# A change to a kernel

A Trainium2 kernel in Tile. Each change is traced through the code before it is run; then its result is given, and at the end why.

## The inputs

From the reference program:

~~~python
D_MODEL = 2048
BATCH = 1
SEQ = 256
DEPTH = 1
RMS_EPS = 1e-6
RWKV_WIDTH = D_MODEL // 2
RWKV_HEAD = 64
RWKV_HEADS = RWKV_WIDTH // RWKV_HEAD
DECAY_RANK = 64
AAA_RANK = 64
GATE_RANK = 160
RWKV_GN_EPS = 64e-5
S5_WIDTH = D_MODEL // 2
S5_GROUP = 16
S5_GROUPS = S5_WIDTH // S5_GROUP
S5_STATE = 64
DT_MIN = 1e-3
DT_MAX = 1e-1
N_GROUPS = 4
EXPERTS_PER_GROUP = 8
N_EXPERTS = N_GROUPS * EXPERTS_PER_GROUP
TOP_K_INNER = 2
D_EXPERT = D_MODEL // 4
RWKV_SPLITS = [RWKV_WIDTH, 2 * RWKV_WIDTH, 3 * RWKV_WIDTH, 3 * RWKV_WIDTH + DECAY_RANK, 3 * RWKV_WIDTH + DECAY_RANK + AAA_RANK]
RWKV_COLS = 3 * RWKV_WIDTH + DECAY_RANK + AAA_RANK + GATE_RANK
IN_SPLITS = [RWKV_COLS, RWKV_COLS + S5_WIDTH, RWKV_COLS + S5_WIDTH + D_MODEL]
IN_COLS = RWKV_COLS + S5_WIDTH + 2 * D_MODEL
kernel_name = "hybrid_rwkv7_s5_hmoe_block"
~~~

The reference program's inputs, by name, type and shape:

~~~text
x: float32 [1, 256, 2048]
norm_mix_g: float32 [1, 2048]
w_in: float32 [1, 2048, 8480]
rwkv_mu: float32 [1, 3360]
rwkv_w0: float32 [1, 1024]
rwkv_w_up: float32 [1, 64, 1024]
rwkv_a0: float32 [1, 1024]
rwkv_a_up: float32 [1, 64, 1024]
rwkv_g_up: float32 [1, 160, 1024]
rwkv_k_k: float32 [1, 1024]
rwkv_k_a: float32 [1, 1024]
rwkv_r_k: float32 [1, 16, 64]
rwkv_ln_w: float32 [1, 1024]
rwkv_ln_b: float32 [1, 1024]
rwkv_w_out: float32 [1, 1024, 2048]
s5_lam_re: float32 [1, 64, 64]
s5_lam_im: float32 [1, 64, 64]
s5_log_step: float32 [1, 64]
s5_b_re: float32 [1, 64, 64, 16]
s5_b_im: float32 [1, 64, 64, 16]
s5_c_re: float32 [1, 64, 16, 64]
s5_c_im: float32 [1, 64, 16, 64]
s5_d: float32 [1, 1024]
s5_w_glu_v: float32 [1, 1024, 2048]
s5_w_glu_g: float32 [1, 1024, 2048]
w_out: float32 [1, 2048, 2048]
norm_ffn_g: float32 [1, 2048]
router_group_w: float32 [1, 2048, 4]
router_group_b: float32 [1, 4]
router_expert_w: float32 [1, 2048, 32]
router_expert_b: float32 [1, 32]
moe_w_gate: float32 [1, 32, 2048, 512]
moe_w_up: float32 [1, 32, 2048, 512]
moe_w_down: float32 [1, 32, 512, 2048]
norm_final_g: float32 [2048]
~~~

## The kernel

This version passes the check below. Parts that the changes do not touch are left out, as marked.

~~~python
import math
from contextlib import ExitStack
import concourse.bass as bass
import concourse.tile as tile
from concourse import mybir
from concourse.masks import make_identity
from concourse._compat import with_exitstack
F32 = mybir.dt.float32
F32R = mybir.dt.float32r
I32 = mybir.dt.int32
AF = mybir.ActivationFunctionType
OP = mybir.AluOpType
AX = mybir.AxisListType
PSUM = bass.MemoryType.PSUM
DRAM = bass.MemoryType.DRAM
T = 256
D = 2048
W = 1024
NE = 32
CAP = 64
RMS_EPS = 1e-6
GN_EPS = 64e-5
C0 = math.exp(-0.5)
MAGIC = 12582912.0
TWO_PI = 2.0 * math.pi
DBG = None
PC = {}
# ... lines 28 to 32 left out
NPC = _o
class Timeline:
    LAT = 0.12
    def __init__(self):
        self.clk = dict.fromkeys(("pe", "dve", "act", "pool", "dma"), 0.0)
        self.wr, self.rd = {}, {}
    def _cells(self, ap):
        row, n = ap.ap[0]
        row = row or 1 << 30
        p, c = divmod(ap.offset, row)
        ext = sum(st * (k - 1) for st, k in ap.ap[1:])
        nm = ap.tensor.name
        if nm not in self.wr:
            self.wr[nm], self.rd[nm] = {}, {}
        return nm, [(q, x) for q in range(p // 32, (p + n - 1) // 32 + 1) for x in range(c // 32, (c + ext) // 32 + 1)]
    def late(self, aps, d):
        for ap in aps:
            nm, cells = self._cells(ap)
            w = self.wr[nm]
            w.update((x, (w[x][0] + d, "dma")) for x in cells)
    def run(self, eng, cost, outs, ins, after=0.0, own=0.0):
        t = max(self.clk[eng], after)
        reads = [self._cells(a) for a in ins]
        writes = [self._cells(a) for a in outs]
        for nm, cells in reads:
            w = self.wr[nm]
            t = max([t] + [w[x][0] + (own if w[x][1] == eng else self.LAT) for x in cells if x in w])
        for nm, cells in writes:
            for d in (self.wr[nm], self.rd[nm]):
                t = max([t] + [d[x][0] + self.LAT for x in cells if x in d and d[x][1] != eng])
        end = t + cost
        for nm, cells in writes:
            self.wr[nm].update(dict.fromkeys(cells, (end, eng)))
        for nm, cells in reads:
            self.rd[nm].update(dict.fromkeys(cells, (end, eng)))
        self.clk[eng] = end
        return end
    def ready(self, *aps):
        t = 0.0
        for ap in aps:
            nm, cells = self._cells(ap)
            w = self.wr[nm]
            t = max([t] + [w[x][0] + self.LAT for x in cells if x in w])
        return t
class Paced:
    def __init__(self, eng, kind, tl):
        self._e, self._k, self._tl = eng, kind, tl
        self.after = 0.0
    def __getattr__(self, name):
        f = getattr(self._e, name)
        def g(*a, **k):
            aps = [x for x in a if hasattr(x, "tensor")]
            outs = [k[n] for n in ("out", "accum_out") if k.get(n) is not None]
            if not (a and "out" in k):
                outs.append(aps.pop(0)) if "out" not in k else None
            ins = aps + [x for n, x in k.items() if n not in ("out", "accum_out") and hasattr(x, "tensor")]
            n = 1
            for d in outs[-1].shape[1:]:
                n *= d
            own = 0.0
            if self._k == "pe":
                if name == "transpose":
                    c = 0.85e-3 * n
                else:
                    r, w = k["rhs"], k["lhsT"]
                    c = 0.42e-3 * n if r.dtype == F32R else 1.68e-3 * max(n, 64)
                    if w.shape[1] <= 64:
                        c *= 0.5 if w.shape[1] == 64 else 0.3
            elif self._k == "act":
                c = 0.2 + n * 0.84e-3
            elif name == "dma_start":
                c = 1.0
            else:
                fast = name in ("tensor_scalar", "tensor_copy", "memset")
                c = 0.07 + n * (0.52e-3 if fast else 6.3e-3 if name == "reciprocal" else 1.04e-3)
                own = 0.1
            self._tl.run(self._k, c, outs, ins, self.after, own)
# ... lines 110 to 113 left out
_BLOCKS = (["u%d" % j for j in range(8)] + ["lora", "xg"] + [c + str(j) for c in "rkv" for j in range(8)] +
           ["ga%d" % j for j in range(16)] + ["gb%d" % j for j in range(16)])
@with_exitstack
def hybrid_block(ctx: ExitStack, tc: tile.TileContext, x, win, win32, par, lora, gup, sb, sc, wglu, wro, wout,
# ... lines 118 to 120 left out
    cp = ctx.enter_context(tc.tile_pool(name="cp", bufs=1))
    ar = ctx.enter_context(tc.tile_pool(name="ar", bufs=1))
    psA = ctx.enter_context(ExitStack())
    pm = psA.enter_context(tc.tile_pool(name="pm", bufs=1, space=PSUM))
    sf = psA.enter_context(tc.tile_pool(name="sf", bufs=1))
    sw = psA.enter_context(tc.tile_pool(name="sw", bufs=1))
    pools = [sf]
    dr = ctx.enter_context(tc.tile_pool(name="dr", bufs=1, space=DRAM))
    cnt = [0]
    NA, NB, NW = 16, 4, 2
    live = [0]
    def dbg(name, ap, shape):
        if DBG is not None:
            DBG(nc, name, ap, shape)
    def slot(name, dtype=F32):
        cnt[0] += 1
        live[0] += 1
        assert live[0] <= NA, name
        dbg("alloc", f"{name}_{cnt[0]}", None)
        return ar.tile([128, 2048], dtype, tag="a", bufs=NA, name=f"{name}_{cnt[0]}")
    def half(name, dtype=F32):
        cnt[0] += 1
        return ar.tile([128, 1024], dtype, tag="b", bufs=NB + 1, name=f"{name}_{cnt[0]}")
    def free(n=1):
        live[0] -= n
    def room(n):
        return live[0] + n <= NA
    def stile(shape, tag, bufs=2, dtype=F32):
        cnt[0] += 1
        return pools[0].tile(shape, dtype, tag=tag, bufs=bufs, name=f"{tag}_{cnt[0]}")
    tl = Timeline()
    clk = tl.clk
# ... lines 153 to 157 left out
    SEGS = (blocks("u", 8) + ["lora", "xg", "w32"], rkv(0), blocks("gb", 16), rkv(1), blocks("ga", 16),
# ... lines 159 to 175 left out
    class Experts:
        def __init__(self):
            self.n = self.pos = self.spare = 0
            self.t = {}
        def issue(self, upto=10 ** 6, spare=0):
            while self.n < min(upto, len(etiles)) and room(1 + spare):
                t = slot("wt")
                k, src = etiles[self.n]
                nc.sync.dma_start(t.rearrange("p (k c) -> p k c", k=k) if k > 1 else t, src)
                self.t[self.n] = t
                self.n += 1
        def next(self):
            self.issue(self.pos + 1)
            self.pos += 1
            return self.t.pop(self.pos - 1)
        def done(self, n):
            free(n)
            self.issue(spare=self.spare)
    xw = Experts()
    class Halves:
        def __init__(self):
            self.pos = self.nd = self.nh = 0
            self.raw, self.hi, self.lo = {}, {}, {}
            self.there, self.free, self.end = [], [], {}
        def load(self, upto):
            while self.nd < min(upto, len(halves)):
                src, w = halves[self.nd]
                t = half("wr")
                d = t[:, :w] if len(src.shape) == 2 else t.rearrange("p (k c) -> p k c", k=2)
                nc.sync.dma_start(d, src)
                self.raw[self.nd] = t
                clk["dma"] = max(clk["dma"], self.free[self.nd - NB] if self.nd >= NB else 8.0) + 1.5
                self.there.append(clk["dma"] + 2.0)
                self.nd += 1
        def make(self, n, tag):
            w = halves[n][1]
            t = sw.tile([128, 1024], F32R, tag=tag, bufs=NW + 1, name=f"{tag}{n}")
            if w < 1024:
                pool.memset(t[:, w:w + 128].bitcast(F32), 0.0)
            return t, w
        def next(self):
            i = self.pos
            self.end[i - 1] = clk["pe"]
            while self.nh < min(i + NW + 1, len(halves)):
                n = self.nh
                self.load(n + NB)
                raw = self.raw.pop(n)
                act.after = dve.after = max(self.end.get(n - NW - 1, 0.0), self.there[n])
                t, w = self.make(n, "wh")
                act.copy(t[:, :w], raw[:, :w])
                self.hi[n] = t
                t, w = self.make(n, "wl")
                dve.tensor_tensor(t[:, :w], raw[:, :w], self.hi[n].bitcast(F32)[:, :w], op=OP.subtract)
                act.after = dve.after = 0.0
                self.lo[n] = t
                self.free.append(clk["dve"])
                self.nh += 1
            self.pos += 1
            return self.hi.pop(i), self.lo.pop(i)
    def split(hi, lo, src):
        act.copy(hi, src)
        dve.tensor_tensor(lo, src, hi.bitcast(F32), op=OP.subtract)
    hv = Halves()
    def mm3(ps, w, a, start, stop):
        for i, (x_, y_) in enumerate(((0, 0), (0, 1), (1, 0))):
            pe.matmul(ps, lhsT=w[x_], rhs=a[y_], start=start and i == 0, stop=stop and i == 2)
# ... lines 242 to 245 left out
    prm = cp.tile([128, NPC], F32, name="prm")
    nc.gpsimd.dma_start(prm, par)
    def P(n, j=0, w=1):
        return prm[:, PC[n] + j:PC[n] + j + w]
    ident = cp.tile([128, 128], F32, name="ident")
    make_identity(nc, ident)
    jp = half("jp")[:, :128]
    pool.iota(jp, pattern=[[1, 128]], base=0, channel_multiplier=-1, allow_small_or_imprecise_dtypes=True)
    iot = cp.tile([128, T], F32, name="iot")
    pool.iota(iot, pattern=[[1, T]], base=0, channel_multiplier=0, allow_small_or_imprecise_dtypes=True)
    mask = cp.tile([128, 2, 128], F32, name="mask")
    dve.tensor_scalar(mask[:, 0], jp, 0.0, None, op0=OP.is_gt)
    dve.tensor_scalar(mask[:, 1], jp, 0.0, None, op0=OP.is_ge)
    bones = cp.tile([128, 128], F32, name="bones")
    dve.memset(bones, 0.0)
    dve.memset(bones[:64, :64], 1.0)
    dve.memset(bones[64:, 64:], 1.0)
    bmean = cp.tile([128, 128], F32, name="bmean")
    dve.tensor_scalar(bmean, bones, 1.0 / 64, None, op0=OP.mult)
    hsel = cp.tile([128, 4, 8], F32, name="hsel")
    dve.memset(hsel, 0.0)
# ... lines 267 to 269 left out
    hsel_t = cp.tile([8, 4, 128], F32, name="hsel_t")
    cst = cp.tile([128, 8], F32, name="cst")
    for i, v in enumerate((RMS_EPS, GN_EPS, MAGIC, math.pi / 2, 1.0)):
        dve.memset(cst[:, i:i + 1], v)
    c_rms, c_gn, c_magic, c_hpi = (cst[:, i:i + 1] for i in range(4))
    dvd = cp.tile([128, 64], F32, name="dvd")
    om_mu = dvd[:, 0:27]
    dve.tensor_scalar(om_mu, P("mu", 0, 27), -1.0, 1.0, op0=OP.mult, op1=OP.add)
    om_ka = dvd[:, 32:40]
    dve.tensor_scalar(om_ka, P("ka", 0, 8), -1.0, 1.0, op0=OP.mult, op1=OP.add)
    def pmm():
        cnt[0] += 1
        return pm.tile([128, 512], F32, tag="mm", bufs=2, name=f"mm_{cnt[0]}")
    def ps5():
        cnt[0] += 1
        return pm.tile([128, 512], F32, tag="s5", bufs=2, name=f"s5_{cnt[0]}")
    def psd():
        cnt[0] += 1
        return pm.tile([128, 512], F32, tag="sd", bufs=4, name=f"sd_{cnt[0]}")
    hT = [[slot("hT", F32R) for _ in range(2)] for _ in range(2)]
    def hk(k):
        return [t[k // 8][:, (k % 8) * 256:(k % 8 + 1) * 256] for t in hT]
    ps = psd()
    for b in range(4):
        pe.transpose(ps[:8, b * 128:(b + 1) * 128], hsel[:, b], ident)
    dve.tensor_copy(hsel_t.rearrange("p a b -> p (a b)"), ps[:8])
    def rstd(ss, eps_ap, scale):
        r = stile([128, 1], "rs", 4)
        act.activation(r, ss, AF.Sqrt, bias=eps_ap, scale=scale)
        dve.reciprocal(r, r)
        return r
    xs, rr = [], []
    for i in range(2):
        sq = slot("sq")
        ss = stile([128, 1], "ss", 4)
        act.activation(sq, xt[i], AF.Square, accum_out=ss)
        xs.append(sq)
        rr.append(ss)
    for i in range(2):
        r = rstd(rr[i], c_rms, 1.0 / D)
        for g in range(4):
            cs = slice(g * 512, (g + 1) * 512)
            dve.tensor_scalar(xs[i][:, cs], xt[i][:, cs], r, None, op0=OP.mult)
    hr = slot("hr")
    for g in range(4):
        for i in range(2):
            ps = psd()
            for j in range(4):
                pe.transpose(ps[:, j * 128:(j + 1) * 128], xs[i][:, (4 * g + j) * 128:(4 * g + j + 1) * 128], ident)
            w_ = hr[:, (g % 2 * 2 + i) * 512:(g % 2 * 2 + i + 1) * 512].rearrange("p (j t) -> p j t", j=4)
            dve.tensor_mul(w_, ps.rearrange("p (j t) -> p j t", j=4),
                           P("mixg", 4 * g, 4)[:, :, None].to_broadcast([128, 4, 128]))
            o = 4 * g % 8 * T
            hi, lo = (t[g // 2][:, o:o + 4 * T].rearrange("p (j t) -> p j t", j=4)[:, :, i * 128:(i + 1) * 128]
# ... lines 324 to 327 left out
    done = set()
    def proj(ncol=128):
        ps = pmm()
        if ncol == 32:
            w = hv.next()
            for k in range(16):
                mm3(ps[:, :T], [t[:, k * 32:k * 32 + 128] for t in w], hk(k), k == 0, k == 15)
                if k == 7:
                    yield
            return ps
        yield from block([hk(k) for k in range(16)], ps)
        return ps
    def block(acts, ps):
        n = len(acts)
        for k in range(n):
            if k % 8 == 0:
                w = hv.next()
            mm3(ps[:, :T], [t[:, k % 8 * 128:k % 8 * 128 + 128] for t in w], acts[k], k == 0, k == n - 1)
            if k % 4 == 3 and k < n - 1:
                yield
    St = {}
    def s5():
# ... lines 350 to 384 left out
        dve.tensor_mul(c["ki"], c["sn"], lre)
        dve.tensor_mul(c["t2"], c["cs"], lim)
        dve.tensor_sub(c["ki"], c["ki"], c["t2"])
        dve.tensor_mul(c["ki"], c["ki"], c["t0"])
# ... lines 389 to 414 left out
        def load_b(kb):
            Bt[kb] = stile([128, 2, 128], "Bt")
            pool.dma_start(Bt[kb], sb[:, kb * 256:(kb + 1) * 256].rearrange("p (a m) -> p a m", a=2))
        load_b(0)
        def tables(q):
            E = stile([128, 3, T], "E", 3)
# ... lines 421 to 434 left out
        def u_of(kb):
            return St["u"][:, kb * T:(kb + 1) * T]
        def bu_of(q):
            kb, qi = divmod(q, 4)
            bu = ps5()
            if qi == 0 and kb < 7:
                load_b(kb + 1)
            for a in range(2):
                pe.matmul(bu[:, a * T:(a + 1) * T], lhsT=Bt[kb][32 * qi:32 * qi + 32, a],
                          rhs=u_of(kb)[32 * qi:32 * qi + 32], start=True, stop=True)
            return bu
        def out_of(q, pA, pB, yp):
            qi = q % 4
            for i, (cv, r) in enumerate(((CRv, pA[:, :T]), (CRv, pB[:, T:]), (CINv, pB[:, :T]), (CINv, pA[:, T:]))):
                pe.matmul(yp[32 * qi:32 * qi + 32, :T], lhsT=cv[:, q], rhs=r, start=(i == 0), stop=(i == 3))
        def skip_of(kb, yp):
            dve.scalar_tensor_tensor(u_of(kb), u_of(kb), P("sd", kb), yp[:, :T], op0=OP.mult, op1=OP.add)
        Es, tabs = {}, []
        def start_table(q):
            g = tables(q)
            Es[q] = next(g)
            tabs.append(g)
        def step_tables():
            for g in list(tabs):
                try:
                    next(g)
                except StopIteration:
                    tabs.remove(g)
        start_table(0)
        start_table(1)
        while tabs:
            yield
            step_tables()
        while ("u", 0) not in done:
            yield "wait"
        bus = {0: bu_of(0)}
        prods, yps = {}, {}
        for q in range(32):
            yield bus[q], Es[q]
            step_tables()
            if q + 2 < 32:
                start_table(q + 2)
            E, bu = Es.pop(q), bus.pop(q)
            wv = stile([128, 4 * T], "V")
            V1, V2 = wv[:, 0:2 * T], wv[:, 2 * T:]
            b3 = bu.rearrange("p (a t) -> p a t", a=2)
            dve.tensor_mul(V1.rearrange("p (a t) -> p a t", a=2), b3, E[:, 0:1].to_broadcast([128, 2, T]))
            dve.tensor_mul(V2.rearrange("p (a t) -> p a t", a=2), b3, E[:, 1:3])
            if q > 4 and q % 4 == 1:
                skip_of(q // 4 - 1, yps.pop(q // 4 - 1))
            yield prods[q - 1] if q else 0
            step_tables()
            if q:
                if (q - 1) % 4 == 0:
                    yps[(q - 1) // 4] = ps5()
                out_of(q - 1, *prods.pop(q - 1), yps[(q - 1) // 4])
            if q + 1 < 32:
                while ("u", (q + 1) // 4) not in done:
                    yield "wait"
                bus[q + 1] = bu_of(q + 1)
            dve.tensor_sub(V1[:, :T], V1[:, :T], V2[:, T:])
            dve.tensor_sub(V1[:, T:], V1[:, T:], V2[:, :T])
            rho = c["rho"][:, q:q + 1].to_broadcast([128, T])
            dve.tensor_tensor_scan(V2[:, :T], rho, V1[:, :T], 0.0, op0=OP.mult, op1=OP.add)
            dve.tensor_tensor_scan(V2[:, T:], rho, V1[:, T:], 0.0, op0=OP.mult, op1=OP.add)
            yield 0
            step_tables()
            z3 = V2.rearrange("p (a t) -> p a t", a=2)
            dve.tensor_mul(V1.rearrange("p (a t) -> p a t", a=2), z3, E[:, 0:1].to_broadcast([128, 2, T]))
            dve.tensor_mul(z3, z3, E[:, 1:3])
            prods[q] = (V1, V2)
        yield prods[31]
        out_of(31, *prods.pop(31), yps[7])
        free()
        skip_of(7, yps.pop(7))
        for i in range(2):
            hs = slice(i * 1024, (i + 1) * 1024)
            act.activation(St["u"][:, hs], St["u"][:, hs], AF.Gelu_apprx_tanh)
            yield 0
        done.add("z")
    def rwkv(hf):
        while ("v", hf) not in done:
            yield "wait"
        while not room(5):
            yield "wait"
        B4 = range(4)
        lor = slot("lor")[:, :1024]
        pool.dma_start(lor, lora)
        RK, VB = St["rk", hf], St["vb", hf]
        r_, k_ = RK[:, :1024], RK[:, 1024:]
        v_, bo = VB[:, :1024], VB[:, 1024:]
        col = lambda n, b: P(n, 4 * hf + b)
        blk = lambda ap, b: ap[:, b * T:(b + 1) * T]
        bcol = lambda b: slice((4 * hf + b) * 128, (4 * hf + b + 1) * 128)
        KS = slot("KS")
        k1, k2 = KS[:, :1024], KS[:, 1024:]
        for b in B4:
            act.activation(blk(k1, b), blk(k_, b), AF.Square, scale=col("kk", b))
        yield k1
        pn = psd()
        for b in B4:
            pe.matmul(pn[:8, :T], lhsT=hsel[:, b], rhs=blk(k1, b), start=(b == 0), stop=(b == 3))
        nrm = stile([8, T], "nrm", 1)
        dve.tensor_scalar(nrm, pn[:8, :T], 1e-24, None, op0=OP.max)
        act.activation(nrm, nrm, AF.Sqrt)
        dve.reciprocal(nrm, nrm)
        yield nrm, lor
        SA = slot("SA")
        s_, a_ = SA[:, :1024], SA[:, 1024:]
        for b in B4:
            for i, (dst, bias) in enumerate(((s_, "w0"), (a_, "a0"))):
                ps = psd()
                pe.matmul(ps[:, :T], lhsT=lor[64 * i:64 * i + 64, bcol(b)], rhs=St["lw"][64 * i:64 * i + 64, :],
                          start=True, stop=True)
                act.activation(blk(dst, b), ps[:, :T], AF.Sigmoid, bias=col(bias, b))
            ps = psd()
            pe.matmul(ps[:, :T], lhsT=hsel_t[:, b], rhs=nrm, start=True, stop=True)
            dve.scalar_tensor_tensor(blk(k1, b), blk(k_, b), col("kk", b), ps[:, :T], op0=OP.mult, op1=OP.mult)
            yield 0
        free()
        PI = slot("PI")
        PP, IP = (PI[:, i * 1024:(i + 1) * 1024].rearrange("p (m t) -> p m t", m=8) for i in range(2))
        ones = cst[:, 4:5].to_broadcast([128, 128])
        for m in range(8):
            dve.tensor_tensor_scan(IP[:, m], ones, s_[:, m * 128:(m + 1) * 128], 0.0, op0=OP.mult, op1=OP.add)
        fac = stile([128, 4], "fac")
        mid = stile([128, 8, 1], "mid")
        IP4 = IP.rearrange("p (b c) t -> p b c t", c=2)
        dve.tensor_copy(mid, IP[:, :, 63:64])
        dve.tensor_sub(fac, IP4[:, :, 0, 127], IP4[:, :, 0, 63])
        dve.tensor_add(fac, fac, IP4[:, :, 1, 63])
        dve.tensor_sub(IP, IP, mid.to_broadcast([128, 8, 128]))
        act.activation(PP, IP, AF.Exp, scale=-C0)
        act.activation(IP, IP, AF.Exp, scale=C0)
        sfac = stile([128, 4], "sfac")
        act.activation(sfac, fac, AF.Exp, scale=-C0)
        act.activation(mid, mid, AF.Exp, scale=C0)
        for b in B4:
            act.activation(blk(k2, b), blk(a_, b), AF.Identity, scale=col("ka", b),
                           bias=om_ka[:, 4 * hf + b:4 * hf + b + 1])
        yield k2
        AR = slot("AR")
        ar4 = AR.rearrange("p (m a t) -> p m a t", m=8, a=2)
        m8 = lambda ap: ap.rearrange("p (m t) -> p m t", m=8)
        BK = slot("BK")
        dve.tensor_mul(a_, k1, a_)
        yield 0
        dve.scalar_tensor_tensor(ar4[:, :, 0, 1:], m8(k1)[:, :, 1:], -1.0, PP[:, :, :127], op0=OP.mult, op1=OP.mult)
        dve.scalar_tensor_tensor(ar4[:, :, 0, 0:1], m8(k1)[:, :, 0:1], -1.0, mid, op0=OP.mult, op1=OP.mult)
        yield 0
        dve.tensor_mul(m8(BK[:, :1024]), m8(a_), IP)
        yield 0
        dve.tensor_mul(k1, k_, k2)
        yield 0
        dve.tensor_mul(m8(BK[:, 1024:]), m8(k1), IP)
        yield 0
        dve.tensor_mul(ar4[:, :, 1], m8(r_), PP)
        yield 0
        dve.tensor_mul(s_, r_, k1)
        free(3)
        yield BK
        TM = slot("TM")
        for i, (src, c) in enumerate(((v_, 0), (v_, 1), (BK[:, :1024], 0), (BK[:, 1024:], 0))):
            ps = psd()
            for b in B4:
                pe.transpose(ps[:, b * 128:(b + 1) * 128], src[:, b * T + c * 128:b * T + c * 128 + 128], ident)
            act.copy(TM[:, i * 512:(i + 1) * 512], ps)
            yield 0
        VT = [TM[:, 0:512], TM[:, 512:1024]]
        BT, KT = TM[:, 1024:1536], TM[:, 1536:2048]
        for b in B4:
            rkb = stile([128, 128], "rkb")
            dve.tensor_scalar(rkb, bones, col("rk", b), None, op0=OP.mult)
            ps = psd()
            pe.matmul(ps[:, :T], lhsT=rkb, rhs=blk(s_, b), start=True, stop=True)
            dve.tensor_mul(blk(bo, b), blk(v_, b), ps[:, :T])
            yield 0
        free()
        while not room(3):
            yield "wait"
        psc = [psd(), psd()]
        for p_ in psc:
            dve.memset(p_, 0.0)
        def score(o, b, c, hp, ki, a):
            pr = slice(64 * hp, 64 * hp + 64)
            lh = BK[pr, ki * 1024 + (2 * b + c) * 128:ki * 1024 + (2 * b + c + 1) * 128]
            rh = ar4[pr, 2 * b + c, a]
            pe.matmul(psc[hp][0:64, o:o + 128], lhsT=lh[:, 0:64], rhs=rh, start=True, stop=True)
            pe.matmul(psc[hp][64:128, o + 64:o + 128], lhsT=lh[:, 64:128], rhs=rh[:, 64:128], start=True, stop=True)
        def masked(dst, hp, mk):
            dve.tensor_mul(dst.rearrange("p (x t) -> p x t", x=4), psc[hp].rearrange("p (x t) -> p x t", x=4),
                           mask[:, mk:mk + 1].to_broadcast([128, 4, 128]))
        def strict(dst, ki, c):
            for b in B4:
                for hp in range(2):
                    score(b * 128, b, c, hp, ki, 0)
            for hp in range(2):
                masked(dst[:, hp * 512:(hp + 1) * 512], hp, 0)
            yield 0
        def upto(dst, c):
            for bh in range(2):
                for b2 in range(2):
                    for ki in range(2):
                        for hp in range(2):
                            score((2 * b2 + ki) * 128, 2 * bh + b2, c, hp, ki, 1)
                for hp in range(2):
                    masked(dst[:, (hp * 2 + bh) * 512:(hp * 2 + bh + 1) * 512], hp, 1)
                yield 0
        AB = slot("AB")
        for c in range(2):
            yield from strict(AB[:, c * 1024:(c + 1) * 1024], 0, c)
        ad = dr.tile([16, 4, 32, 32], F32, tag="ad", bufs=2, name=f"ad{hf}")
        td = dr.tile([64, 1024], F32, tag="td", bufs=2, name=f"td{hf}")
        ab3 = AB.rearrange("p (m t) -> p m t", m=16)
        for bb in range(4):
            pr = slice(32 * bb, 32 * bb + 32)
            pool.dma_start(ad[:, bb].rearrange("m s t -> s m t"), ab3[pr, :, 32 * bb:32 * bb + 32])
        ts_ = slot("ts")
        A_, TT = ts_[:64, :1024], ts_[:64, 1024:]
        pool.dma_start(A_, ad.rearrange("m b s t -> (m b) (s t)"))
        dve.memset(TT, 0.0)
        dve.memset(TT[:, 0:1024:33], 1.0)
        tm = v_[:64]
        yield A_
        A3 = A_.rearrange("p (s t) -> p s t", s=32)
        T3 = TT.rearrange("p (s t) -> p s t", s=32)
        for s in range(31):
            n, w = s + 1, 31 - s
            tv = tm[:, :n * w].rearrange("p (a b) -> p a b", a=n)
            dve.tensor_mul(tv, A3[:, s:s + 1, s + 1:].to_broadcast([64, n, w]),
                           T3[:, 0:n, s:s + 1].to_broadcast([64, n, w]))
            dve.tensor_add(T3[:, 0:n, s + 1:], T3[:, 0:n, s + 1:], tv)
            yield 0
# ... lines 668 to 671 left out
        TL = ug[:, 1536:].rearrange("p (m t) -> p m t", m=16)
# ... lines 673 to 675 left out
        YY = v_
        pool.memset(Sb, 0.0)
        yield 0
        for c in range(2):
            m_of = lambda h: (c * 2 + h % 2) * 4 + h // 2
            mat = lambda X, h: X[:, m_of(h) * 128:(m_of(h) + 1) * 128]
            KA = half("KA")
            yield from strict(KA, 1, c)
            R = slot("R")
# ... lines 685 to 724 left out
            yp = psd()
            for b in B4:
                yo = yp[:, 128 * b:128 * b + 128]
                for hp in range(2):
                    h = 2 * b + hp
                    hs = slice(64 * h, 64 * h + 64)
                    o = yo[64 * hp:64 * hp + 64]
                    pe.matmul(o, lhsT=U[:, hs], rhs=rv(h, 0), start=True, stop=False, skip_group_check=True)
                    pe.matmul(o, lhsT=VT[c][:, hs], rhs=rv(h, 1), start=False, stop=not c,
                              skip_group_check=True)
                if c:
                    pe.matmul(yo, lhsT=Sb[:, b], rhs=ar4[:, 2 * b + c, 1], start=False, stop=True,
                              skip_group_check=True)
            act.copy(YY.rearrange("p (b c t) -> p b c t", b=4, c=2)[:, :, c],
                     yp.rearrange("p (b t) -> p b t", b=4))
            free()
        yield YY
        free(4)
        dbg("y%d" % hf, YY, [128, 1024])
        if hf == 0:
            St["yf"] = slot("Yf")
        q1 = slot("gn")[:, :1024]
        gut = slot("gu")
        gu1, gu2 = gut[:, :1024], gut[:32, 1024:]
        pool.dma_start(gu1, gup[:128, :])
        pool.dma_start(gu2, gup[128:, :])
        for i in range(2):
            hs = slice(512 * i, 512 * i + 512)
            ps = psd()
            pe.matmul(ps, lhsT=bmean, rhs=YY[:, hs], start=True, stop=True)
            dve.tensor_sub(YY[:, hs], YY[:, hs], ps)
            act.activation(q1[:, hs], YY[:, hs], AF.Square)
        yield q1
        pn = psd()
        for b in B4:
            pe.matmul(pn[:8, :T], lhsT=hsel[:, b], rhs=blk(q1, b), start=(b == 0), stop=(b == 3))
        nrm = stile([8, T], "nrm", 1)
        act.activation(nrm, pn[:8, :T], AF.Sqrt, bias=c_gn[:8], scale=1.0 / 64)
        dve.reciprocal(nrm, nrm)
        yield nrm, gu1
        for b in B4:
            ps = psd()
            pe.matmul(ps[:, :T], lhsT=hsel_t[:, b], rhs=nrm, start=True, stop=True)
            dve.tensor_mul(blk(YY, b), blk(YY, b), ps[:, :T])
            act.activation(blk(YY, b), blk(YY, b), AF.Identity, scale=col("lnw", b), bias=col("lnb", b))
            yield 0
        for b in B4:
            ps = psd()
            pe.matmul(ps[:, :T], lhsT=gu1[:, bcol(b)], rhs=St["xg1"], start=True, stop=False)
            pe.matmul(ps[:, :T], lhsT=gu2[:, bcol(b)], rhs=St["xg2"], start=False, stop=True)
            dve.tensor_add(blk(YY, b), blk(YY, b), blk(bo, b))
            o = (4 * hf + b) * T
            dve.tensor_mul(St["yf"][:, o:o + T], blk(YY, b), ps[:, :T])
            yield 0
        free(3)
        done.add(("y", hf))
    def heads():
        yield from rwkv(0)
        yield from rwkv(1)
    def shift(dst, ps, mcol, M=128):
        mu = P("mu", mcol)[:M]
        act.activation(dst, ps[:M, :T], AF.Copy, scale=om_mu[:M, mcol:mcol + 1])
        dve.scalar_tensor_tensor(dst[:, 1:], ps[:M, :T - 1], mu, dst[:, 1:], op0=OP.mult, op1=OP.add)
    sg = [[None, None], [None, None]]
    sgd = dr.tile([2, 128, 2048], F32, name="sgd")
    sgj = lambda i, j: sg[i][j // 8][:, (j % 8) * T:(j % 8 + 1) * T]
    def front():
        St["u"] = slot("u")
        for j in range(8):
            ps = yield from proj()
            act.copy(St["u"][:, j * T:(j + 1) * T], ps[:, :T])
            done.add(("u", j))
            yield
        lw = sf.tile([128, T], F32, name="lw")
        ps = yield from proj()
        shift(lw, ps, 24)
        act.activation(lw[:64], lw[:64], AF.Tanh)
        St["lw"] = lw
        yield
        xg1 = sf.tile([128, T], F32, name="xg1")
        xg2 = sf.tile([32, T], F32, name="xg2")
        ps = yield from proj()
        shift(xg1, ps, 25)
        act.activation(xg1, xg1, AF.Sigmoid)
        yield
        ps = yield from proj(32)
        shift(xg2, ps, 26, 32)
        act.activation(xg2, xg2, AF.Sigmoid)
        St["xg1"], St["xg2"] = xg1, xg2
        yield
        def rkv(hf):
            while not room(2):
                yield "drain"
            RK, VB = slot("RK"), slot("VB")
            for ti, (t, o) in enumerate(((RK, 0), (RK, 1024), (VB, 0))):
                for b in range(4):
                    ps = yield from proj()
                    shift(t[:, o + b * T:o + (b + 1) * T], ps, 8 * ti + 4 * hf + b)
                    yield
            St["rk", hf], St["vb", hf] = RK, VB
            dbg("rk%d" % hf, RK, [128, 2048])
            done.add(("v", hf))
# ... lines 827 to 841 left out
        def glu():
# ... lines 843 to 855 left out
            for j in range(16):
# ... lines 857 to 859 left out
                yield from block(zk, pg)
                tg = stile([128, T], "tg")
                act.activation(tg, pg[:, :T], AF.Sigmoid)
                dve.tensor_mul(sgj(1, j), sgj(1, j), tg)
                dve.tensor_mul(sgj(1, j), sgj(1, j), pv[:, :T])
                yield
            free(2)
        yield from rkv(0)
        yield from gate(1)
        yield from rkv(1)
        yield from gate(0)
        free(4)
        yield from glu()
        while ("y", 1) not in done:
            yield "drain"
        Y = (slot("Yh", F32R), slot("Yl", F32R))
        for i in range(2):
            hs = slice(i * 1024, (i + 1) * 1024)
            split(Y[0][:, hs], Y[1][:, hs], St["yf"][:, hs])
        free()
        mh = [[slot("mix", F32R) for _ in range(2)] for _ in range(2)]
        St["mix"] = lambda k: [t[k // 8][:, (k % 8) * T:(k % 8 + 1) * T] for t in mh]
        yk = [[t[:, k * T:(k + 1) * T] for t in Y] for k in range(8)]
        for j in range(16):
            ps = pmm()
            for _ in block(yk, ps):
                pass
            tg = stile([128, T], "tg")
            dve.tensor_mul(tg, sgj(0, j), ps[:, :T])
            dve.tensor_add(tg, tg, sgj(1, j))
            split(*St["mix"](j), tg)
            if j == 7:
                free(2)
        free(4)
    class Side:
        def __init__(self, gen):
            self.gen, self.ready, self.alive = gen, 0.0, True
        def advance(self):
            try:
                d = next(self.gen)
            except StopIteration:
                self.alive = False
                return False
            if isinstance(d, str):
                return False
            self.ready = tl.ready(*(d if isinstance(d, tuple) else (d,))) if d is not None and d is not ZERO else 0.0
            return True
    ZERO = 0
    LEAD, SIDE = 2.0, 2.5
    sides = [Side(heads()), Side(s5())]
    stuck = 0
    for tok in front():
        now = clk["pe"]
        if tok == "drain":
            stuck = 0 if any(s_.alive and s_.ready <= now and s_.advance() for s_ in sides) else stuck + 1
            clk["pe"] += 0.2 * (stuck > 0)
            assert stuck < 200, (live[0], sorted(map(str, done)))
            continue
        while any(s_.alive and s_.ready <= clk["pe"] < now + SIDE and clk["dve"] <= clk["pe"] + LEAD and
                  clk["act"] <= clk["pe"] + LEAD and s_.advance() for s_ in sides):
            pass
    dbg("front", clk, None)
    mix = St["mix"]
    acc = [slot("acc") for _ in range(2)]
    for i in range(2):
        nc.gpsimd.dma_start(acc[i], x[i * 128:(i + 1) * 128, :])
    rt = slot("rt")
    rwt = rt[:, :576].rearrange("p (k e) -> p k e", k=16)
    nc.gpsimd.dma_start(rwt, rw)
    rbt = cp.tile([128, 36], F32, name="rbt")
    nc.gpsimd.dma_start(rbt, rb.to_broadcast([128, 36]))
    dve.tensor_mul(rwt, rwt, P("ffng", 0, 16)[:, :, None].to_broadcast([128, 16, 36]))
    ssp = cp.tile([128, 2, 4], F32, name="ssp")
    pl = psd()
    for n in range(4):
        pss = [pmm(), pmm()] if n % 2 else [ps5(), ps5()]
        for kh in range(8):
            w = hv.next()
            if kh % 3 == 2:
                xw.issue(xw.n + 1)
            for i in range(2):
                for kk in range(2):
                    k = 2 * kh + kk
                    a = [t[:, i * 128:(i + 1) * 128] for t in mix(k)]
                    wk = [t[:, kk * 512:(kk + 1) * 512] for t in w]
                    for x_, y_ in ((0, 0), (0, 1), (1, 0)):
                        pe.matmul(pss[i], lhsT=a[x_], rhs=wk[y_], start=(k == 0 and x_ + y_ == 0),
                                  stop=(k == 15 and x_ == 1))
        for i in range(2):
            ps = pss[i]
            a = acc[i][:, n * 512:(n + 1) * 512]
            dve.tensor_add(a, a, ps)
# ... lines 952 to 967 left out
    pq = psB.enter_context(tc.tile_pool(name="pq", bufs=1, space=PSUM))
    pools[0] = psB.enter_context(tc.tile_pool(name="sB", bufs=1))
    def pst(tag, bufs, shape=(128, 512)):
        cnt[0] += 1
        return pq.tile(list(shape), F32, tag=tag, bufs=bufs, name=f"{tag}_{cnt[0]}")
    rsx = []
    lg = cp.tile([128, 2, 36], F32, name="lg")
# ... lines 975 to 985 left out
    R = lambda n, w: stile([128, 2] + list(w), "ro_" + n, 1)
    io8 = iot[:, None, 0:8]
    def first_max(src, w, nm):
        m = R(nm + "m", [1])
        dve.tensor_reduce(m, src, axis=AX.X, op=OP.max)
        eq = R(nm + "e", [w])
        dve.tensor_tensor(eq, src, m.to_broadcast([128, 2, w]), op=OP.is_lt)
        dve.scalar_tensor_tensor(eq, eq, 100.0, iot[:, None, 0:w].to_broadcast([128, 2, w]), op0=OP.mult, op1=OP.add)
        ix = R(nm + "i", [1])
        dve.tensor_reduce(ix, eq, axis=AX.X, op=OP.min)
        oh = R(nm + "o", [w])
        dve.tensor_tensor(oh, iot[:, None, 0:w].to_broadcast([128, 2, w]), ix.to_broadcast([128, 2, w]), op=OP.is_equal)
        return m, oh
# ... lines 999 to 1063 left out
    ovd = dr.tile([NE, 128, 2], F32, name="ovd")
# ... lines 1065 to 1092 left out
        ps = pst("tr", 2)
# ... lines 1094 to 1121 left out
    for _ in gather(0):
# ... lines 1123 to 1132 left out
        xg, _, gs = G4[e // 4]
        lh = lambda k: xg[k // 8][:, (k % 8) * 256 + (e % 4) * 64:(k % 8) * 256 + (e % 4) * 64 + 64]
# ... lines 1135 to 1148 left out
        for _ in sq_:
# ... lines 1150 to 1177 left out
    for _ in sq_:
# ... lines 1179 to 1243 left out
    col = lambda a: a.reshape(-1, 128).T
# ... lines 1245 to 1273 left out
_OUTS = [((T, D), "float32")]
def kernel(**inputs):
# ... lines 1276 to 1282 left out
    for name, a in _lay_out(inputs).items():
        a = _np.ascontiguousarray(a)
        arrays[f"in_{name}_dram"] = a
        args[name] = nc.dram_tensor(f"in_{name}_dram", a.shape, _mybir.dt.from_np(a.dtype), kind="ExternalInput").ap()
    shape, dtype = _OUTS[0]
    args["out"] = nc.dram_tensor("out_0_dram", shape, _mybir.dt.from_np(_np.dtype(dtype)), kind="ExternalOutput").ap()
# ... lines 1289 to 1293 left out
~~~

## The check

Each version is built for the chip and then run in the instruction-level simulator with its race detector on. The run must end, and the outputs must be finite and agree with the reference within bounds. A version can fail by a data race, a semaphore race, a deadlock, NaN or inf, wrong values, a read of memory that it has not written, or a refusal by the build. The simulator fills memory that was never written with NaN and refuses most reads of bytes that still belong to an earlier tile. Tile gives a tile its slot at its first write; tiles of one tag take their slots in the order in which the code first writes them, while other ready work may be reordered; a deadlock over slots is found when the kernel is built.

## Change 1, to the kernel above

~~~diff
--- before.py
+++ after.py
@@ -71,8 +71,8 @@
         t = 0.0
         for ap in aps:
             nm, cells = self._cells(ap)
-            w = self.wr[nm]
-            t = max([t] + [w[x][0] + self.LAT for x in cells if x in w])
+            for d in (self.wr[nm], self.rd[nm]):
+                t = max([t] + [d[x][0] + self.LAT for x in cells if x in d])
         return t
 class Paced:
     def __init__(self, eng, kind, tl):
@@ -282,10 +282,10 @@
         return pm.tile([128, 512], F32, tag="mm", bufs=2, name=f"mm_{cnt[0]}")
     def ps5():
         cnt[0] += 1
-        return pm.tile([128, 512], F32, tag="s5", bufs=2, name=f"s5_{cnt[0]}")
+        return pm.tile([128, 512], F32, tag="s5", bufs=3, name=f"s5_{cnt[0]}")
     def psd():
         cnt[0] += 1
-        return pm.tile([128, 512], F32, tag="sd", bufs=4, name=f"sd_{cnt[0]}")
+        return pm.tile([128, 512], F32, tag="sd", bufs=3, name=f"sd_{cnt[0]}")
     hT = [[slot("hT", F32R) for _ in range(2)] for _ in range(2)]
     def hk(k):
         return [t[k // 8][:, (k % 8) * 256:(k % 8 + 1) * 256] for t in hT]
@@ -467,10 +467,10 @@
             step_tables()
         while ("u", 0) not in done:
             yield "wait"
-        bus = {0: bu_of(0)}
+        bus = {0: bu_of(0), 1: bu_of(1)}
         prods, yps = {}, {}
         for q in range(32):
-            yield bus[q], Es[q]
+            yield [bus[q], Es[q]]
             step_tables()
             if q + 2 < 32:
                 start_table(q + 2)
@@ -482,16 +482,16 @@
             dve.tensor_mul(V2.rearrange("p (a t) -> p a t", a=2), b3, E[:, 1:3])
             if q > 4 and q % 4 == 1:
                 skip_of(q // 4 - 1, yps.pop(q // 4 - 1))
-            yield prods[q - 1] if q else 0
+            yield (bu,) + (prods[q - 1] if q else ())
             step_tables()
             if q:
                 if (q - 1) % 4 == 0:
                     yps[(q - 1) // 4] = ps5()
                 out_of(q - 1, *prods.pop(q - 1), yps[(q - 1) // 4])
-            if q + 1 < 32:
-                while ("u", (q + 1) // 4) not in done:
+            if q + 2 < 32:
+                while ("u", (q + 2) // 4) not in done:
                     yield "wait"
-                bus[q + 1] = bu_of(q + 1)
+                bus[q + 2] = bu_of(q + 2)
             dve.tensor_sub(V1[:, :T], V1[:, :T], V2[:, T:])
             dve.tensor_sub(V1[:, T:], V1[:, T:], V2[:, :T])
             rho = c["rho"][:, q:q + 1].to_broadcast([128, T])
@@ -534,6 +534,7 @@
         pn = psd()
         for b in B4:
             pe.matmul(pn[:8, :T], lhsT=hsel[:, b], rhs=blk(k1, b), start=(b == 0), stop=(b == 3))
+        yield [pn[:8]]
         nrm = stile([8, T], "nrm", 1)
         dve.tensor_scalar(nrm, pn[:8, :T], 1e-24, None, op0=OP.max)
         act.activation(nrm, nrm, AF.Sqrt)
@@ -542,21 +543,23 @@
         SA = slot("SA")
         s_, a_ = SA[:, :1024], SA[:, 1024:]
         for b in B4:
-            for i, (dst, bias) in enumerate(((s_, "w0"), (a_, "a0"))):
-                ps = psd()
-                pe.matmul(ps[:, :T], lhsT=lor[64 * i:64 * i + 64, bcol(b)], rhs=St["lw"][64 * i:64 * i + 64, :],
-                          start=True, stop=True)
-                act.activation(blk(dst, b), ps[:, :T], AF.Sigmoid, bias=col(bias, b))
-            ps = psd()
-            pe.matmul(ps[:, :T], lhsT=hsel_t[:, b], rhs=nrm, start=True, stop=True)
-            dve.scalar_tensor_tensor(blk(k1, b), blk(k_, b), col("kk", b), ps[:, :T], op0=OP.mult, op1=OP.mult)
-            yield 0
+            pw, pk = psd(), psd()
+            for i in range(2):
+                pe.matmul(pw[:, i * T:(i + 1) * T], lhsT=lor[64 * i:64 * i + 64, bcol(b)],
+                          rhs=St["lw"][64 * i:64 * i + 64, :], start=True, stop=True)
+            pe.matmul(pk[:, :T], lhsT=hsel_t[:, b], rhs=nrm, start=True, stop=True)
+            yield [pw, pk]
+            act.activation(blk(s_, b), pw[:, :T], AF.Sigmoid, bias=col("w0", b))
+            act.activation(blk(a_, b), pw[:, T:], AF.Sigmoid, bias=col("a0", b))
+            dve.scalar_tensor_tensor(blk(k1, b), blk(k_, b), col("kk", b), pk[:, :T], op0=OP.mult, op1=OP.mult)
+            yield pw, pk
         free()
         PI = slot("PI")
         PP, IP = (PI[:, i * 1024:(i + 1) * 1024].rearrange("p (m t) -> p m t", m=8) for i in range(2))
         ones = cst[:, 4:5].to_broadcast([128, 128])
         for m in range(8):
             dve.tensor_tensor_scan(IP[:, m], ones, s_[:, m * 128:(m + 1) * 128], 0.0, op0=OP.mult, op1=OP.add)
+        yield 0
         fac = stile([128, 4], "fac")
         mid = stile([128, 8, 1], "mid")
         IP4 = IP.rearrange("p (b c) t -> p b c t", c=2)
@@ -564,21 +567,25 @@
         dve.tensor_sub(fac, IP4[:, :, 0, 127], IP4[:, :, 0, 63])
         dve.tensor_add(fac, fac, IP4[:, :, 1, 63])
         dve.tensor_sub(IP, IP, mid.to_broadcast([128, 8, 128]))
+        yield [IP]
         act.activation(PP, IP, AF.Exp, scale=-C0)
+        yield 0
         act.activation(IP, IP, AF.Exp, scale=C0)
         sfac = stile([128, 4], "sfac")
         act.activation(sfac, fac, AF.Exp, scale=-C0)
         act.activation(mid, mid, AF.Exp, scale=C0)
+        yield 0
         for b in B4:
             act.activation(blk(k2, b), blk(a_, b), AF.Identity, scale=col("ka", b),
                            bias=om_ka[:, 4 * hf + b:4 * hf + b + 1])
-        yield k2
+            if b % 2:
+                yield 0
         AR = slot("AR")
         ar4 = AR.rearrange("p (m a t) -> p m a t", m=8, a=2)
         m8 = lambda ap: ap.rearrange("p (m t) -> p m t", m=8)
         BK = slot("BK")
         dve.tensor_mul(a_, k1, a_)
-        yield 0
+        yield [PI]
         dve.scalar_tensor_tensor(ar4[:, :, 0, 1:], m8(k1)[:, :, 1:], -1.0, PP[:, :, :127], op0=OP.mult, op1=OP.mult)
         dve.scalar_tensor_tensor(ar4[:, :, 0, 0:1], m8(k1)[:, :, 0:1], -1.0, mid, op0=OP.mult, op1=OP.mult)
         yield 0
@@ -598,48 +605,45 @@
             ps = psd()
             for b in B4:
                 pe.transpose(ps[:, b * 128:(b + 1) * 128], src[:, b * T + c * 128:b * T + c * 128 + 128], ident)
+            yield [ps]
             act.copy(TM[:, i * 512:(i + 1) * 512], ps)
             yield 0
         VT = [TM[:, 0:512], TM[:, 512:1024]]
         BT, KT = TM[:, 1024:1536], TM[:, 1536:2048]
-        for b in B4:
-            rkb = stile([128, 128], "rkb")
-            dve.tensor_scalar(rkb, bones, col("rk", b), None, op0=OP.mult)
+        for b in (0, 2):
+            rkb = [stile([128, 128], "rkb") for _ in range(2)]
+            for i in range(2):
+                dve.tensor_scalar(rkb[i], bones, col("rk", b + i), None, op0=OP.mult)
+            yield rkb[1]
             ps = psd()
-            pe.matmul(ps[:, :T], lhsT=rkb, rhs=blk(s_, b), start=True, stop=True)
-            dve.tensor_mul(blk(bo, b), blk(v_, b), ps[:, :T])
+            for i in range(2):
+                pe.matmul(ps[:, i * T:(i + 1) * T], lhsT=rkb[i], rhs=blk(s_, b + i), start=True, stop=True)
+            yield [ps]
+            dve.tensor_mul(bo[:, b * T:(b + 2) * T], v_[:, b * T:(b + 2) * T], ps)
             yield 0
         free()
         while not room(3):
             yield "wait"
-        psc = [psd(), psd()]
-        for p_ in psc:
-            dve.memset(p_, 0.0)
-        def score(o, b, c, hp, ki, a):
-            pr = slice(64 * hp, 64 * hp + 64)
-            lh = BK[pr, ki * 1024 + (2 * b + c) * 128:ki * 1024 + (2 * b + c + 1) * 128]
-            rh = ar4[pr, 2 * b + c, a]
-            pe.matmul(psc[hp][0:64, o:o + 128], lhsT=lh[:, 0:64], rhs=rh, start=True, stop=True)
-            pe.matmul(psc[hp][64:128, o + 64:o + 128], lhsT=lh[:, 64:128], rhs=rh[:, 64:128], start=True, stop=True)
-        def masked(dst, hp, mk):
-            dve.tensor_mul(dst.rearrange("p (x t) -> p x t", x=4), psc[hp].rearrange("p (x t) -> p x t", x=4),
-                           mask[:, mk:mk + 1].to_broadcast([128, 4, 128]))
+        def scores(dst, c, which, mk):
+            pss = [psd(), psd()]
+            for x, (b, ki, a) in enumerate(which):
+                for hp in range(2):
+                    pr = slice(64 * hp, 64 * hp + 64)
+                    o = ki * 1024 + (2 * b + c) * 128
+                    pe.matmul(pss[hp][:, x * 128:x * 128 + 128], lhsT=BK[pr, o:o + 128], rhs=ar4[pr, 2 * b + c, a],
+                              start=True, stop=True)
+            yield list(pss)
+            for hp in range(2):
+                dve.tensor_mul(dst[hp].rearrange("p (x t) -> p x t", x=4), pss[hp].rearrange("p (x t) -> p x t", x=4),
+                               mask[:, mk:mk + 1].to_broadcast([128, 4, 128]))
         def strict(dst, ki, c):
-            for b in B4:
-                for hp in range(2):
-                    score(b * 128, b, c, hp, ki, 0)
-            for hp in range(2):
-                masked(dst[:, hp * 512:(hp + 1) * 512], hp, 0)
-            yield 0
+            yield from scores([dst[:, hp * 512:(hp + 1) * 512] for hp in range(2)], c, [(b, ki, 0) for b in B4], 0)
+            yield dst
         def upto(dst, c):
             for bh in range(2):
-                for b2 in range(2):
-                    for ki in range(2):
-                        for hp in range(2):
-                            score((2 * b2 + ki) * 128, 2 * bh + b2, c, hp, ki, 1)
-                for hp in range(2):
-                    masked(dst[:, (hp * 2 + bh) * 512:(hp * 2 + bh + 1) * 512], hp, 1)
-                yield 0
+                yield from scores([dst[:, (hp * 2 + bh) * 512:(hp * 2 + bh + 1) * 512] for hp in range(2)], c,
+                       [(2 * bh + b2, ki, 1) for b2 in range(2) for ki in range(2)], 1)
+                yield dst
         AB = slot("AB")
         for c in range(2):
             yield from strict(AB[:, c * 1024:(c + 1) * 1024], 0, c)
@@ -758,24 +762,24 @@
         pn = psd()
         for b in B4:
             pe.matmul(pn[:8, :T], lhsT=hsel[:, b], rhs=blk(q1, b), start=(b == 0), stop=(b == 3))
+        yield [pn[:8]]
         nrm = stile([8, T], "nrm", 1)
         act.activation(nrm, pn[:8, :T], AF.Sqrt, bias=c_gn[:8], scale=1.0 / 64)
         dve.reciprocal(nrm, nrm)
         yield nrm, gu1
         for b in B4:
-            ps = psd()
+            ps, pg = psd(), psd()
             pe.matmul(ps[:, :T], lhsT=hsel_t[:, b], rhs=nrm, start=True, stop=True)
+            pe.matmul(pg[:, :T], lhsT=gu1[:, bcol(b)], rhs=St["xg1"], start=True, stop=False)
+            pe.matmul(pg[:, :T], lhsT=gu2[:, bcol(b)], rhs=St["xg2"], start=False, stop=True)
+            yield [ps, pg]
             dve.tensor_mul(blk(YY, b), blk(YY, b), ps[:, :T])
             act.activation(blk(YY, b), blk(YY, b), AF.Identity, scale=col("lnw", b), bias=col("lnb", b))
-            yield 0
-        for b in B4:
-            ps = psd()
-            pe.matmul(ps[:, :T], lhsT=gu1[:, bcol(b)], rhs=St["xg1"], start=True, stop=False)
-            pe.matmul(ps[:, :T], lhsT=gu2[:, bcol(b)], rhs=St["xg2"], start=False, stop=True)
+            yield [YY]
             dve.tensor_add(blk(YY, b), blk(YY, b), blk(bo, b))
             o = (4 * hf + b) * T
-            dve.tensor_mul(St["yf"][:, o:o + T], blk(YY, b), ps[:, :T])
-            yield 0
+            dve.tensor_mul(St["yf"][:, o:o + T], blk(YY, b), pg[:, :T])
+            yield ps, pg
         free(3)
         done.add(("y", hf))
     def heads():
@@ -893,7 +897,7 @@
         free(4)
     class Side:
         def __init__(self, gen):
-            self.gen, self.ready, self.alive = gen, 0.0, True
+            self.gen, self.ready, self.alive, self.eng = gen, 0.0, True, "pe"
         def advance(self):
             try:
                 d = next(self.gen)
@@ -902,20 +906,22 @@
                 return False
             if isinstance(d, str):
                 return False
-            self.ready = tl.ready(*(d if isinstance(d, tuple) else (d,))) if d is not None and d is not ZERO else 0.0
+            self.eng = "dve" if isinstance(d, list) else "pe"
+            self.ready = 0.0 if d is None or isinstance(d, int) else tl.ready(*(d if isinstance(d, (tuple, list)) else (d,)))
             return True
-    ZERO = 0
-    LEAD, SIDE = 2.0, 2.5
+        def can(self, now):
+            return self.alive and self.ready <= max(now, clk[self.eng])
+    LEAD, SIDE = 4.0, 4.0
     sides = [Side(heads()), Side(s5())]
     stuck = 0
     for tok in front():
         now = clk["pe"]
         if tok == "drain":
-            stuck = 0 if any(s_.alive and s_.ready <= now and s_.advance() for s_ in sides) else stuck + 1
+            stuck = 0 if any(s_.can(now) and s_.advance() for s_ in sides) else stuck + 1
             clk["pe"] += 0.2 * (stuck > 0)
             assert stuck < 200, (live[0], sorted(map(str, done)))
             continue
-        while any(s_.alive and s_.ready <= clk["pe"] < now + SIDE and clk["dve"] <= clk["pe"] + LEAD and
+        while any(s_.can(clk["pe"]) and clk["pe"] < now + SIDE and clk["dve"] <= clk["pe"] + LEAD and
                   clk["act"] <= clk["pe"] + LEAD and s_.advance() for s_ in sides):
             pass
     dbg("front", clk, None)
~~~

### Trace

1. Hunks, in the diff's order.
- `Timeline.ready` also takes `self.rd`; this is the Python pacing model and touches no buffer.
- `ps5`: tag "s5" bufs 2 to 3. `psd`: tag "sd" bufs 4 to 3. Both are in PSUM pool `pm`.
- `s5`: `bus` is prefilled with `bu_of(0)` and `bu_of(1)`; the look-ahead becomes `q + 2`; the yields change type. Touches "s5", "Bt", `St["u"]`.
- `rwkv`: added yields after `pn`, the scans, the exps and the transposes.
- Sigmoid loop: two [128, 512] tiles `pw`, `pk` replace three; both lora matmuls go into `pw`.
- `rkb` loop: two blocks a trip into one `ps`, two "rkb" tiles live.
- `psc`, its memsets, `score` and `masked` give way to `scores` with a fresh `pss` pair.
- Group-norm and gate loops merge, with `ps` and `pg` live together.
- `Side.can`, `LEAD`, `SIDE` change the order of emission.

2. PSUM space. Each tile is 512 fp32, 2 KiB a partition, one bank. Before: 2 + 2 + 4 = 8. After: "mm" 2, "s5" 3, "sd" 3, again 8 banks, 16384 of 16384 bytes. It fits exactly.

3. Does tag "s5" run out with the deeper look-ahead? First writes in code order: `bu0`, `bu1`, then one `bu` a trip.
- q=0: the two `tensor_mul` lines read `bu0`; `bu2` takes the third slot.
- q=1: `bu1` is read; `yps[0]` takes the slot of `bu0`, `bu3` that of `bu1`. Live: `bu2`, `yps[0]`, `bu3`.
- q=2 to 4: each new `bu` takes the slot read earlier in the same trip.
- q=5: `bu5` is read and `skip_of(0, ...)` reads `yps[0]`; only then are `yps[1]` and `bu7` written. Live: `bu6`, `yps[1]`, `bu7`.
- q=29: `skip_of(6)`, `yps[7]`, `bu31`. For q=30 and 31 the test `q + 2 < 32` is false.
The peak is three, and every release is emitted ahead of the write that needs it.

4. `u` and "Bt". `bu_of(1)` has kb=0, so the wait on `("u", 0)` covers it. `bu_of(q + 2)` waits on `("u", (q + 2) // 4)`, the block it reads. `skip_of(0)` overwrites `u_of(0)` at q=5, after `bu_of(3)` at q=1. `load_b(2)` runs in `bu_of(4)` at q=2, after the last reader of `Bt[0]`, so two slots suffice.

5. Tag "sd" at three slots. The printed code holds two at most: `pw`/`pk`, `pss`, `ps`/`pg`. The long-lived `psc` pair is gone, which frees two slots during the chunk loop. Lines 685 to 724 are left out, so their use of `psd` is not judged.

6. The sigmoid loop. Before, `ps = psd()` stood inside the loop over `i`, so each matmul had its own tile and its own bank. Now:
`pe.matmul(pw[:, i * T:(i + 1) * T], lhsT=lor[64 * i:64 * i + 64, bcol(b)], rhs=St["lw"][64 * i:64 * i + 64, :], start=True, stop=True)`
- hf=0, b=0, i=0: operands on SBUF partitions 0 to 63; the stationary operand is [64, 128]; output on PSUM partitions 0 to 127, columns 0 to 255, bytes 0 to 1023.
- i=1: operands on partitions 64 to 127; output on partitions 0 to 127, columns 256 to 511, bytes 1024 to 2047 of the same bank.
The Trainium skill, TensorE: Matmul & The Clock Gate, states that the row of the tile position follows the start partition of the operands, and that matmuls in distinct row groups run at the same time, starting a few ns apart. These two sit at rows 0 and 64 and are adjacent in the PE stream.

7. Does anything keep the two writes apart? The Trainium skill, PSUM — Partial Sum Buffer, states that different row tiles may not access one bank at once, that software must synchronise them, and that two such writes to one bank and quadrant raise the collision error. Disjoint columns do not help, since all four quadrants of the bank are shared. The second matmul reads `lor` and `St["lw"]`, nothing the first produces. No yield or other instruction lies between them; `yield [pw, pk]` comes after both. Tile gives two TensorE instructions queue order only, and its stated exception is this case of two row tiles writing one bank. Program order of start and end does not prevent overlap. This is a bank conflict on each of 8 trips (b 0 to 3, hf 0 and 1), whatever the pacing.

8. Is that finding contradicted by neighbouring code? `bu_of` puts both halves in one bank, but both use rows `32 * qi`, one row tile. The old `score` and the new `scores` both give `hp` = 0 and 1, rows 0 and 64, separate tiles. The new `bu_of(0)`, `bu_of(1)` pair has rows 0 and 32 in two live "s5" tiles, hence two banks. Of these, only `pw` mixes row tiles. The values would otherwise hold: the second `start=True` clears bits and leaves the finished first half as data.

9. `scores`. Each of four trips writes `pss[hp][:, x * 128:x * 128 + 128]` on all 128 partitions, so all 512 columns are written before the masked read and the dropped memsets are not needed. The quarter once skipped (partitions 64 to 127, columns 0 to 63) now holds products; `mask` is zero there because `jp` = column minus partition is negative. `IP` is centred on column 63 and the exponent is at most C0 × 64 ≈ 39 per factor, so a product stays near e^78, under the fp32 limit near e^88, and zero times it is zero. The offsets match: x = 2·b2 + ki in `upto`, x = b in `strict`.

10. `rkb` loop. Both matmuls use all 128 rows, one row tile; `ps` is fully written, and `bo[:, b*T:(b+2)*T]` is 512 wide. `stile` defaults to bufs=2 and the b=2 pair follows the matmuls that read the b=0 pair.

11. Merged gate loop. `pg` takes `gu1` (128 rows) and then `gu2` (32 rows from partition 0) as one group, unchanged from the old tile. Per block the order is multiply, affine, add `bo`, gate, as before. `Side.advance` accepts lists, tuples, single operands and 0; `ready` needs only the address cells.

12. Weighing. Space, slots, coverage and values close in steps 2 to 4 and 9 to 11. The hidden `psd` users with three slots could deadlock the build, which is possible and not shown. The `pw` pair of step 7 is certain on every schedule and is met first at hf=0, b=0. The builder might refuse the pair instead, but no printed line shows such a check. The forecast is a PSUM bank conflict between two row tiles, reported as a data race.

Verdict before the run: it fails with a data race (chance of passing: 15 in 100).

### Result

The version failed with a data race.

~~~text
PsumBankConflict: PSUM bank conflict (core 0): PE WRITE(sd_187_2288) and the earlier PE WRITE(sd_187_2288) both use PSUM bank 2, partitions 0-31, and nothing orders them: the earlier instruction is PE instruction #1307 and engine PE is only synchronized with PE instructions through #1224. PSUM collision: two Tensor Engine matmuls from different row tiles (stationary operands at SBUF partitions 0 and 64, tiling mode 64x128) write the same PSUM bank quadrant (partitions 0-127 and 0-127) without ordering. The PE array runs different row tiles of one tiling mode concurrently; on trn2 this is NRT error 1004 (PSUM_COLLISION) at 4 or more fp32 columns per matmul and silently wrong sums at 1-2 columns.
Prior Instruction I-2290 :  PE Matmult wait:S[DMASW7_49]>=16 out=[dt.float32@sd_187_2288_set:[[512, 128], [1, 256]]] in=[dt.float32@lw_899_set:[[256, 64], [1, 256]], dt.float32@lor_177_2187_set:[[2048, 64], [1, 128]]] start_tensor_calc=True stop_tensor_calc=True tile_size=(64, 128) tile_position=(0, 0) 
Current Instruction I-2291 :  PE Matmult out=[dt.float32@sd_187_2288_set+256:[[512, 128], [1, 256]]] in=[dt.float32@lw_899_set+16384:[[256, 64], [1, 256]], dt.float32@lor_177_2187_set+131072:[[2048, 64], [1, 128]]] start_tensor_calc=True stop_tensor_calc=True tile_size=(64, 128) tile_position=(64, 0)  update:S[PE_49]+=26
~~~

## Trying a fix

Steps 6 and 7 found this fault. `sd_187_2288` is `pw` at b=0: I-2290 (`tile_position=(0, 0)`) and I-2291 (`(64, 0)`, offset +256) are its i=0 and i=1 matmuls. This repair gives each row tile its own bank; `pk` stays separate.

~~~diff
--- before.py
+++ after.py
@@ -544,14 +544,14 @@
         s_, a_ = SA[:, :1024], SA[:, 1024:]
         for b in B4:
-            pw, pk = psd(), psd()
-            for i in range(2):
-                pe.matmul(pw[:, i * T:(i + 1) * T], lhsT=lor[64 * i:64 * i + 64, bcol(b)],
+            pw, pa, pk = psd(), psd(), psd()
+            for i, p_ in enumerate((pw, pa)):
+                pe.matmul(p_[:, :T], lhsT=lor[64 * i:64 * i + 64, bcol(b)],
                           rhs=St["lw"][64 * i:64 * i + 64, :], start=True, stop=True)
             pe.matmul(pk[:, :T], lhsT=hsel_t[:, b], rhs=nrm, start=True, stop=True)
-            yield [pw, pk]
+            yield [pw, pa, pk]
             act.activation(blk(s_, b), pw[:, :T], AF.Sigmoid, bias=col("w0", b))
-            act.activation(blk(a_, b), pw[:, T:], AF.Sigmoid, bias=col("a0", b))
+            act.activation(blk(a_, b), pa[:, :T], AF.Sigmoid, bias=col("a0", b))
             dve.scalar_tensor_tensor(blk(k1, b), blk(k_, b), col("kk", b), pk[:, :T], op0=OP.mult, op1=OP.mult)
-            yield pw, pk
+            yield pw, pa, pk
         free()
         PI = slot("PI")
~~~

The two lora matmuls now write separate live tiles, hence separate banks. Three "sd" tiles a trip fill exactly three slots; their readers are emitted before the next trip's first writes, and `s5` and `front` draw on other tags. PSUM stays at eight banks. The failing version was already past the build, so the left-out `psd` users did not deadlock with three slots. What remains is a later simulator fault hidden by this one, such as in the new `scores`; step 9 makes that unlikely. Chance of passing: 86 in 100.

The patched version passed the check.

The pass confirms that separate tiles for rows 0 and 64 cure the fault, with no wait written between the two matmuls and the rest of the change kept; the patched version was not run on a chip. It gives up the packing of both lora outputs into one bank, and a trip now holds all three "sd" slots, so the next trip's first write waits until readers of this trip have freed a slot. That `s5` and `front` draw on other tags is read from the printed lines alone, since parts of both are left out. The printed code shows no other place to mend.

## Why change 1 failed

The rule comes from the Trainium skill, PSUM — Partial Sum Buffer: two TensorE writes from different row tiles of one tiling mode must not share a bank and quadrant unsynchronised. In the passing kernel `ps = psd()` stood inside the loop over `i`, which gave each matmul its own tile and bank.

A chip would be harmed: the same page gives error 1004 from 4 fp32 columns per matmul, and these write T = 256.

The trace in hindsight. Step 7 decided it, on the row positions worked out in step 6; both hold, and so does step 12's hf=0, b=0.

Step 5 left unjudged any use of `psd` in the left-out lines 685 to 724. The runs settle both doubts of step 12: the failing version reached the simulator, so the build neither deadlocked on three "sd" slots nor refused the pair. The patched version keeps `scores` without the memsets, and its pass supports step 9 for these inputs in the simulator only; that step's bound counted the exponentials and left out the sizes of the other factors. The trace named no second fault, and the passing run showed none.

To carry over. When a change packs two matmul outputs into one PSUM tile, compare the start partitions of their operands. Different row tiles of one tiling mode that write the same quadrants need separate banks, or a wait or an explicit drain between them, even at disjoint columns.
